# A change to a kernel

A Trainium2 kernel in Tile. Each change is traced through the code before it is run; then its result is given, and at the end why.

## The inputs

From the reference program:

~~~python
D_MODEL = 1024
BATCH = 1
SEQ = 256
DEPTH = 2
DEC_BATCH = 8
DEC_SEQ = 1
PAST_LEN = 256
PAGE_SIZE = 128
N_A_LAYERS = DEPTH // 2
N_B_LAYERS = DEPTH - N_A_LAYERS
S5_GROUP = 16
S5_GROUPS = D_MODEL // S5_GROUP
S5_STATE = 64
DT_MIN = 1e-3
DT_MAX = 1e-1
D_FF = 4 * D_MODEL
HEAD_DIM = 64
N_Q_HEADS = D_MODEL // HEAD_DIM
N_KV_HEADS = 4
Q_PER_KV = N_Q_HEADS // N_KV_HEADS
N_BRANCH = 3
CMP_BLOCK = 32
SEL_BLOCK = 64
N_SEL = 16
WINDOW = 512
CMP_HIDDEN = 4 * HEAD_DIM
Q_BLOCK = 64
ROPE_THETA = 10000.0
RMS_EPS = 1e-6
FORCE_SCORE = 1e3
kernel_name = 's5_nsa_yoco_decoder_step'
~~~

The reference program's inputs, by name, type and shape:

~~~text
x_prompt: float32 [1, 256, 1024]
x_sample: float32 [8, 1, 1024]
cache_cmp_kv: float32 [20, 128, 2, 4, 64]
cache_slc_kv: float32 [20, 128, 2, 4, 64]
cache_win_kv: float32 [8, 256, 2, 4, 64]
state_s5: float32 [1, 8, 64, 64, 2]
page_table: int32 [8, 2]
norm_mix: float32 [2, 1024]
norm_mlp: float32 [2, 1024]
w_up: float32 [2, 1024, 4096]
w_down: float32 [2, 4096, 1024]
s5_a_re: float32 [1, 64, 64]
s5_a_im: float32 [1, 64, 64]
s5_log_dt: float32 [1, 64]
s5_b_re: float32 [1, 64, 64, 16]
s5_b_im: float32 [1, 64, 64, 16]
s5_c_re: float32 [1, 64, 16, 64]
s5_c_im: float32 [1, 64, 16, 64]
s5_d: float32 [1, 1024]
s5_w_glu: float32 [1, 1024, 2048]
kv_norm: float32 [1024]
w_kv: float32 [1024, 1536]
k_norm: float32 [3, 64]
cmp_pos: float32 [2, 32, 64]
cmp_w1: float32 [2, 2048, 256]
cmp_w2: float32 [2, 256, 64]
nsa_w_in: float32 [1, 1024, 1072]
q_norm: float32 [1, 64]
nsa_w_o: float32 [1, 1024, 1024]
~~~

## The kernel

This version passes the check below. Parts that the changes do not touch are left out, as marked.

~~~python
import math
from contextlib import ExitStack
import numpy as np
import concourse.bass as bass
import concourse.tile as tile
from concourse import mybir
from concourse.masks import make_identity
NEG = -1e30
def _rope_tab(pos):
    f = np.power(np.float32(10000.0), -np.arange(32, dtype=np.float32) / np.float32(32)).astype(np.float32)
    a = np.asarray(pos, np.float32)[:, None] * f[None]
    c, s = np.cos(a), np.sin(a)
    return np.concatenate([c, c], 1), np.concatenate([-s, s], 1)
def shape_constants():
    p = np.arange(128)
    d = {}
    d["mask4"] = (p[:, None] // 32 == np.arange(4)[None]) * 1.0
    d["tri"] = np.where(p[None, :] <= p[:, None], 0.0, NEG)
    d["bone"] = (p[:, None] // 64 == p[None, :] // 64) / 64.0
    rot = np.zeros((128, 128))
    for m in range(128):
        if m % 64 < 32:
# ... lines 23 to 30 left out
    d["cs256"] = np.stack([np.tile(c[0], 2), np.tile(np.abs(s[0]) * np.sign(s[0][63] if s[0][63] else 1), 2)], 1)
    d["cs256"][:, 1] = np.tile(np.concatenate([s[0][32:], s[0][32:]]), 2)
# ... lines 33 to 58 left out
def small_constants():
    p = np.arange(128)
    t = p % 64 // 16
    return np.concatenate([t[:, None] == t[None], p[:, None] == 16 * np.arange(4)[None],
                           p[:, None] % 16 == np.arange(16)[None],
                           (p // 16 % 2)[:, None] == np.arange(2)[None]], 1).astype(np.float32)
# ... lines 65 to 67 left out
AF = mybir.ActivationFunctionType
ALU = mybir.AluOpType
AX = mybir.AxisListType
PSUM = bass.MemoryType.PSUM
PI = math.pi
EPS = 1e-6
NT = 264
class Ctx:
    pass
def mult(eng, out, a, b):
    eng.tensor_tensor(out, a, b, ALU.mult)
EXPC = (0.4999999403953552, 0.16666419804096222, 0.04166772961616516, 0.008374846540391445, 0.0013859227765351534)
def exp_acc(nc, pool, out, x, shape):
    V = nc.vector
    t, k, r, q = (pool.tile(shape, F32, tag=f"ex{i}", name=f"ex{i}") for i in range(4))
    s2 = pool.tile(shape, I32, tag="ex4", name="ex4")
# ... lines 84 to 93 left out
def rsqrt_steps(nc, pool, out, v, shape, bufs=None):
    V = nc.vector
    y = pool.tile(shape, F32, tag="rs0", name="rs0", bufs=bufs)
    a = pool.tile(shape, F32, tag="rs1", name="rs1", bufs=bufs)
    s = pool.tile(shape, I32, tag="rs2", name="rs2", bufs=bufs)
# ... lines 99 to 109 left out
def rsqrt_bits(nc, pool, out, v, shape, bufs=None):
    for _ in rsqrt_steps(nc, pool, out, v, shape, bufs):
        pass
def together(a, b, nb=1):
    for _ in a:
        for _ in range(nb):
            next(b, None)
    for _ in b:
        pass
F = dict(n=2, o=7, q=4, r=5)
def s5_stage(K, filler):
    nc, A, O = K.nc, K.A, K.O
    ident, ps = K.ident, K.ps
    V, S, G = nc.vector, nc.scalar, nc.gpsimd
    p, sm, tp = K.s5p, K.s5s, K.s5t
    TT = V.tensor_tensor
    def e8(shape, name, dt=F32):
        return K.e8.tile(shape, dt, tag="e8", name=name)
    tl = sm.tile([128, 1], F32, name="tl")
    S.activation(tl, K.ones[:, 0:1], AF.Sin)
    al = sm.tile([128, 3, 32], F32, name="al")
    nc.sync.dma_start(al, A["s5_al"])
    K.ptab = sm.tile([1, 16], I32, name="ptab")
    nc.sync.dma_start(K.ptab, A["page_table"])
    Bl = p.tile([128, 2, 2, 16, 16], F32, name="Bl")
    gB = p.tile([128, 2, 16, 16], F32, name="gB")
    nc.scalar.dma_start(Bl, A["s5_b"])
    nc.scalar.dma_start(gB, A["s5_gain"])
    K.fs = fs = e8([128, 2336], "fs")
# ... lines 139 to 141 left out
    Cl = p.tile([128, 2, 2, 16, 16], F32, name="Cl")
    nc.scalar.dma_start(Cl, A["s5_c"])
    U = e8([128, 2, 8, 2, 73], "U")
# ... lines 145 to 153 left out
    Bb = p.tile([128, 2, 16, 32], F32, name="Bb")
    V.memset(Bb, 0.0)
    Fb = p.tile([128, 4, 2, 16, 32], F32, name="Fb")
    def zero(t, n):
        S.activation(t, K.ones[:, 0:1].to_broadcast([128, n]), AF.Copy, scale=0.0)
# ... lines 159 to 162 left out
    dt = sm.tile([128, 32], F32, name="dt")
    exp_acc(nc, sm, dt, al[:, 2], [128, 32])
    ad = sm.tile([128, 2, 32], F32, name="ad")
    TT(ad, al[:, 0:2], dt.unsqueeze(1).to_broadcast([128, 2, 32]), ALU.mult)
    ard, aid = ad[:, 0], ad[:, 1]
    kf = sm.tile([128, 32], F32, name="kf")
    MAGIC = 12582912.0
    V.tensor_scalar(kf, aid, 1.0 / (2 * PI), MAGIC, ALU.mult, ALU.add)
    V.tensor_scalar(kf, kf, MAGIC, None, ALU.subtract)
    rs = sm.tile([128, 2, 32], F32, name="rs")
# ... lines 173 to 179 left out
    PIF = 3.1415925
    V.tensor_scalar(r, r, PIF, -PIF, ALU.min, ALU.max)
    sc = sm.tile([128, 2, 32], F32, name="sc")
# ... lines 183 to 185 left out
    mag = sm.tile([128, 32], F32, name="mag")
    exp_acc(nc, sm, mag, ard, [128, 32])
    den = sm.tile([128, 32], F32, name="den")
    t0 = sm.tile([128, 32], F32, name="t0")
    t1 = sm.tile([128, 32], F32, name="t1")
    am1 = sm.tile([128, 32], F32, name="am1")
# ... lines 192 to 195 left out
    def table(n, name):
        return tuple(sm.tile([128, n, 2, 2, 16], F32, name=f"{name}{i}") for i in "xrq")
    def swapped(x):
        return x[:, :, :, ::-1]
    def as_mult(T, a, b, act=False):
        x, r_, q_ = (t[:, a:b].rearrange("p k h r s -> p (k h) r s") for t in T)
        n = 2 * (b - a)
        re = x[:, :, 0:1].to_broadcast([128, n, 2, 16])
        if act:
            S.activation(r_, re, AF.Copy)
            S.activation(q_[:, :, 0], x[:, :, 1], AF.Copy, scale=-1.0)
            S.activation(q_[:, :, 1], x[:, :, 1], AF.Copy)
        else:
            V.tensor_copy(r_, re)
            V.tensor_scalar(q_[:, :, 0], x[:, :, 1], -1.0, None, ALU.mult)
            V.tensor_copy(q_[:, :, 1], x[:, :, 1])
    def tmul(T, o, a, y, n):
        x, r_, q_ = T
        w = sm.tile([128, n, 2, 2, 16], F32, tag="tw", name="tw")
        TT(x[:, o:o + n], x[:, a:a + n], r_[:, y:y + 1].to_broadcast([128, n, 2, 2, 16]), ALU.mult)
        TT(w, swapped(x)[:, a:a + n], q_[:, y:y + 1].to_broadcast([128, n, 2, 2, 16]), ALU.mult)
        TT(x[:, o:o + n], x[:, o:o + n], w, ALU.add)
    PT = PX, PR, PQ = table(5, "p")
# ... lines 219 to 223 left out
    t2 = sm.tile([128, 32], F32, name="t2")
# ... lines 225 to 231 left out
    ZR = sm.tile([128, 2, 2, 16], F32, name="ZR")
    ZQ = sm.tile([128, 2, 2, 16], F32, name="ZQ")
# ... lines 234 to 246 left out
    CQ = sm.tile([128, 4, 2, 2, 16], F32, name="CQ")
# ... lines 248 to 252 left out
    def gain(h):
        TT(Bl[:, h], Bl[:, h], gB[:, h].unsqueeze(1).to_broadcast([128, 2, 16, 16]), ALU.mult)
    def big(shape):
        n = int(np.prod(shape[1:]))
        return tp.tile([128, 2048], F32, tag="big", name="big")[:, 0:n]
    def powers_in(h):
        E[h] = e8([128, 2, 16, 4, 16], f"E{h}")
        e3[h] = p.tile([128, 2, 16, 16], F32, tag="e3", name="e3")
# ... lines 261 to 272 left out
    def bbar_block(h):
        for b in range(2):
            hs = slice(64 * b, 64 * b + 64)
            S.activation(Bb[hs, :, :, 16 * b:16 * b + 16], e3[h][hs], AF.Copy)
    def transpose_in(h):
        ET[h] = e8([128, 8, 2, 128], f"ET{h}")
        ETf = ET[h].rearrange("p q r x -> p (q r) x")
        for i in range(0, 16, 4):
            pt = ps("tr")
            for j in range(4):
                q, ri = (i + j) // 2, (i + j) % 2
                nc.tensor.transpose(pt[:, 128 * j:128 * j + 128],
                                    E[h][:, ri, 2 * q:2 * q + 2].rearrange("p a t c -> p (a t c)"), ident)
            S.activation(ETf[:, i:i + 4], pt[:, 0:512].rearrange("p (n x) -> p n x", x=128), AF.Copy)
    St = K.e16.tile([128, 2, 32, 73], F32, tag="e16", name="St")
# ... lines 288 to 308 left out
    def powers_out(h):
        Fc[h] = e8([128, 4, 2, 16, 16], f"Fc{h}")
        sh = [128, 4, 2, 16, 16]
        kb = lambda x: x[:, 1:5, h].unsqueeze(4).to_broadcast(sh)
        TT(Fc[h], Cl[:, h].unsqueeze(1).to_broadcast(sh), kb(PR), ALU.mult)
        w = big(sh).rearrange("p (k r s c) -> p k r s c", k=4, r=2, c=16)
        TT(w, Cl[:, h, ::-1].unsqueeze(1).to_broadcast(sh), kb(PQ), ALU.mult)
        TT(Fc[h], Fc[h], w, ALU.add)
    def expand(h, a, n):
        for b in range(2):
            hs = slice(64 * b, 64 * b + 64)
            S.activation(Fb[hs, :, :, a:a + n, 16 * b:16 * b + 16].rearrange("p k r s c -> p (k r) s c"),
                         Fc[h][hs, :, :, a:a + n].rearrange("p k r s c -> p (k r) s c"), AF.Copy)
    Kb = [None, None]
    dgn = sm.tile([128, 8], F32, name="dgn")
    dsk = sm.tile([128, 8, 16], F32, name="dsk")
# ... lines 325 to 345 left out
    SX = sm.tile([128, 9, 3, 32], F32, name="sx")
    def scan_tables():
        hs2 = lambda t: t.rearrange("p (h s) -> p h s", h=2)
        V.tensor_copy(hs2(SX[:, 1, 1]), PX[:, 4, :, 0])
        V.tensor_copy(hs2(SX[:, 1, 2]), PQ[:, 4, :, 0])
        V.tensor_copy(hs2(SX[:, 1, 0]), PX[:, 4, :, 1])
        for o, n in ((2, 1), (3, 2), (5, 4)):
            x, y = SX[:, o:o + n, 1:3], o - 1
            w = sm.tile([128, 4, 2, 32], F32, tag="tw", name="sw")[:, 0:n]
            TT(x, SX[:, 1:1 + n, 1:3], SX[:, y:y + 1, 1:2].to_broadcast([128, n, 2, 32]), ALU.mult)
            TT(w, SX[:, 1:1 + n, 2:0:-1], SX[:, y:y + 1, 0:3:2].to_broadcast([128, n, 2, 32]), ALU.mult)
            TT(x, x, w, ALU.add)
            V.tensor_scalar(SX[:, o:o + n, 0], SX[:, o:o + n, 2], -1.0, None, ALU.mult)
    def step(dst, src, n, i):
        sh = [128, 2, 32, n]
        w = tp.tile([128, 2048], F32, tag="big", name="big")
        a, b_ = (w[:, 512 * i:512 * i + 512].rearrange("p (r s n) -> p r s n", r=2, n=8)[:, :, :, 0:n] for i in range(2))
        x, o = St[:, :, :, src:src + n], St[:, :, :, dst:dst + n]
        TT(a, x, SX[:, i, 1:2].to_broadcast([128, 2, 32]).unsqueeze(3).to_broadcast(sh), ALU.mult)
        TT(b_, x[:, ::-1], SX[:, i, 0:3:2].unsqueeze(3).to_broadcast(sh), ALU.mult)
        TT(o, o, a, ALU.add)
        TT(o, o, b_, ALU.add)
    def up():
        for i in range(1, 7):
            step(16 + 8 * i, 8 + 8 * i, 8, 1)
        step(9, 64, 7, 1)
    def carry():
        for s in range(1, 7):
            step(9 + s, 8 + s, 1, 8)
    def down(s0, n):
        sl = slice(s0, s0 + n)
        for r_ in (0, 1):
            for rev in (0, 1):
                w = big([128, n, 7, 7]).rearrange("p (s i x) -> p s i x", i=7, x=7)
                c = St[:, r_ ^ rev, sl, 9:16].unsqueeze(2).to_broadcast([128, n, 7, 7])
                m = SX[:, 1:8, 2 * r_ if rev else 1, sl].rearrange("p i s -> p s i").unsqueeze(3).to_broadcast([128, n, 7, 7])
                o = St[:, r_, sl, 16:72].rearrange("p s (i x) -> p s i x", x=8)[:, :, :, 1:8]
                TT(w, c, m, ALU.mult)
                TT(o, o, w, ALU.add)
    yh, yl = [None], [None]
    def conv(ft, py):
        for d in range(4):
            nc.tensor.matmul(py[:, 8 + 64 * d if d else 0:NT], Kb[ft // 4][:, ft % 4, d],
                             xh[:, ft, 8 if d else 0:NT - 64 * d], start=(d == 0), stop=False)
    def from_states(ft, py):
        for t in range(4):
            for ri in range(2):
                for qd in range(4):
                    sl = 4 * (ft % 4) + qd
                    c0 = 8 if t else 0
                    nc.tensor.matmul(py[32 * qd:32 * qd + 32, c0 + 64 * t:72 + 64 * t], Fb[:, t, ri, sl],
                                     St[:, ri, 16 * (ft // 4) + sl, c0:72], start=False, stop=(t == 3 and ri == 1))
        ge = tp.tile([128, NT], F32, tag="ge", name="ge", bufs=2)
        S.activation(ge, py[:, 0:NT], AF.Gelu_apprx_tanh)
        S.activation(yh[0][:, ft], ge, AF.Copy)
        return ge
# ... lines 402 to 405 left out
    vm = sm.tile([128, 73], F32, name="vm")
    V.tensor_reduce(vm, pm[:, 0:511].rearrange("p (k n) -> p n k", k=7), AX.X, ALU.add)
    V.tensor_scalar(vm, vm, 1.0 / 1024, EPS, ALU.mult, ALU.add)
    rB = sm.tile([128, 73], F32, name="rB")
    rsqrt_bits(nc, sm, rB, vm, [128, 73])
    def scaled(h):
        u = U[:, h].rearrange("p q b n -> p (q b) n")
        TT(u, u, rB.unsqueeze(1).to_broadcast([128, 16, 73]), ALU.mult)
# ... lines 414 to 422 left out
    rb = sm.tile([128, NT], F32, name="rb")
# ... lines 424 to 446 left out
    for ft in range(6):
# ... lines 448 to 450 left out
    for ft in (6, 7):
# ... lines 452 to 454 left out
    def rests(fts):
        for ft in fts:
            TT(yl[0][:, ft], ges[ft], yh[0][:, ft].bitcast(F32), ALU.subtract)
# ... lines 458 to 462 left out
        for ft in range(s0 // 4, (s0 + n) // 4):
# ... lines 464 to 472 left out
    def finals():
# ... lines 474 to 485 left out
        X = fs[:, 1536:1632].rearrange("p (k s) -> p k s", k=3)
# ... lines 487 to 491 left out
        V.tensor_scalar(fin[:, 1], fin[:, 1], -1.0, None, ALU.mult)
        nc.sync.dma_start(O["s5_prompt"], fs[:, 1888:1952])
        yield
    K.finals = finals()
    filler(1000)
    return yh[0], yl[0]
def wload(K, src):
    raw = K.wr.tile([128, 8, 128], F32, tag="raw", name="raw")
    K.nc.sync.dma_start(raw, src)
    return raw
def wsplit(K, raw, n=8, parts=None):
    nc = K.nc
    for c in range(0, n, 4):
        h = K.wh.tile([128, 4, 128], F32R, tag="wh", name="wh")
        l = K.wh.tile([128, 4, 128], F32R, tag="wl", name="wl")
        for cols, src in parts or [(slice(0, 128), raw)]:
            nc.scalar.activation(h[:, :, cols], src[:, c:c + 4], AF.Copy)
            nc.vector.tensor_tensor(l[:, :, cols], src[:, c:c + 4], h[:, :, cols].bitcast(F32), ALU.subtract)
        for k in range(4):
            yield c + k, h[:, k], l[:, k]
def mm3(nc, out, wh, wl, xh, xl, start, stop):
    nc.tensor.matmul(out, wh, xh, start=start, stop=False)
    nc.tensor.matmul(out, wh, xl, start=False, stop=False)
    nc.tensor.matmul(out, wl, xh, start=False, stop=stop)
def split_x(K, src, h, l, g=None):
    nc = K.nc
    if g is None:
        nc.scalar.activation(h, src, AF.Copy)
        nc.vector.tensor_tensor(l, src, h.bitcast(F32), ALU.subtract)
    else:
        nc.scalar.activation(h, src, AF.Copy, scale=g)
        nc.vector.scalar_tensor_tensor(l, src, g, h.bitcast(F32), ALU.mult, ALU.subtract)
class Norm:
    def __init__(self, K):
        self.K = K
        self.acc = K.act.tile([128, NT], F32, tag="nacc", name="nacc")
        self.n = 0
    def add(self, x):
        nc, K = self.K.nc, self.K
        if self.n == 0:
            nc.scalar.activation(self.acc, x, AF.Square)
        else:
            sq = K.tmp.tile([128, NT], F32, tag="t", name="sq")
            nc.scalar.activation(sq, x, AF.Square)
            nc.gpsimd.tensor_tensor(self.acc, self.acc, sq, ALU.add)
        self.n += 1
    def meansq(self):
        nc, K = self.K.nc, self.K
        pt = K.ps("tr")
        nc.tensor.matmul(pt[:, 0:NT], K.ones, self.acc, start=True, stop=True)
        v = K.act.tile([128, NT], F32, tag="nv", name="nv")
        nc.vector.tensor_scalar(v, pt[:, 0:NT], 1.0 / 1024, EPS, ALU.mult, ALU.add)
        return v
def glu(K, gh, gl, xp, x, on_tile):
    nc = K.nc
    wv = K.A["s5_w_glu"]
    for m in range(8):
        pts = []
        for i in (1, 0):
            raw = wload(K, wv[i, m])
            pt = K.ps("mm")
            pts.append(pt)
            for k, h, l in wsplit(K, raw):
                mm3(nc, pt[:, 0:NT], h, l, gh[:, k], gl[:, k], k == 0, k == 7)
            if i == 1:
                sg = K.tmp.tile([128, NT], F32, tag="t", name="sg")
                nc.scalar.activation(sg, pt[:, 0:NT], AF.Sigmoid)
        z = K.tmp.tile([128, NT], F32, tag="t", name="z")
# ... lines 560 to 565 left out
def mlp(K, layer, xh, xl, norm, x, on_tile, side):
    nc = K.nc
    wu, wd = K.A["w_up"][layer], K.A["w_down"][layer]
    hh = [K.hid.tile([128, 8, NT], F32R, tag=f"hh{i}", name=f"hh{i}") for i in range(4)]
    hl = [K.hid.tile([128, 8, NT], F32R, tag=f"hl{i}", name=f"hl{i}") for i in range(4)]
    for m in range(32):
        raw = wload(K, wu[m])
        pt = K.ps("mm")
        for k, h, l in wsplit(K, raw):
            mm3(nc, pt[:, 0:NT], h, l, xh[:, k], xl[:, k], k == 0, k == 7)
        r = K.tmp.tile([128, NT], F32, tag="t", name="r")
        nc.scalar.activation(r, pt[:, 0:NT], AF.Relu)
        a = K.tmp.tile([128, NT], F32, tag="t", name="a")
        nc.vector.tensor_tensor(a, r, r, ALU.mult)
        split_x(K, a, hh[m // 8][:, m % 8], hl[m // 8][:, m % 8])
        if m == 0:
            r2 = norm.meansq()
            nc.vector.reciprocal(r2, r2)
        side(m)
    for m in range(8):
        pt = K.ps("mm")
        for q in range(4):
            raw = wload(K, wd[m, q])
            for k, h, l in wsplit(K, raw):
                mm3(nc, pt[:, 0:NT], h, l, hh[q][:, k], hl[q][:, k],
                    q + k == 0, q == 3 and k == 7)
        z = K.tmp.tile([128, NT], F32, tag="t", name="z")
# ... lines 593 to 595 left out
NP = 'm'
PDP = ()
PDA = ()
CPA = (0,)
PO = 'po'
NEG = -1e30
NPOOL = 20
def e8(K, shape, name, dt=F32):
    return K.e8.tile(shape, dt, tag="e8", name=name)
def comp_loads(K):
    nc = K.nc
    c = K.cp
    K.w2 = c.tile([128, 4, 64], F32, name="w2")
    nc.sync.dma_start(K.w2, K.A["cmp_w2"].rearrange("(x p) e -> p x e", p=128))
    K.gk = c.tile([128, 4, 64], F32, name="gk")
    nc.sync.dma_start(K.gk.rearrange("p a d -> p (a d)"), K.A["gains"].broadcast_to((128, 256)))
def comp_setup(K):
    nc = K.nc
    c = K.cp
    nc.gpsimd.tensor_scalar(K.gk[:, 3], K.gk[:, 3], 0.125, None, ALU.mult)
    K.ccT = c.tile([128, 2, 64], F32, name="ccT")
    rope_tables(K, K.ccT[:, 0], K.ccT[:, 1], K.cst("ccC"), K.cst("ccS"), 0)
    K.bias = c.tile([128, 4], F32, name="cbias")
    K.vcs = c.tile([128, 2, 64], F32, name="vcs")
    K.kcT = c.tile([128, 2, 64], F32, name="kcT")
def rope_tables(K, T1, T2, c, s, gi):
    g = K.gk[:, gi]
    G = K.nc.gpsimd
    G.tensor_tensor(T1, c, g, ALU.mult)
    G.tensor_tensor(T2[:, 0:32], s[:, 0:32], g[:, 32:64], ALU.mult)
    G.tensor_tensor(T2[:, 32:64], s[:, 32:64], g[:, 0:32], ALU.mult)
def comp_norm(K, pool, out, src, n):
    nc, V = K.nc, K.nc.vector
    sq = pool.tile([n, 64], F32, tag="cn", name="csq", bufs=3)
    ss = pool.tile([n, 1], F32, tag="cs1", name="css", bufs=2)
    nc.scalar.activation(sq, src, AF.Square, accum_out=ss)
    V.tensor_scalar(ss, ss, 1.0 / 64, EPS, ALU.mult, ALU.add)
    ri = pool.tile([n, 1], F32, tag="cs1", name="cri", bufs=2)
    rsqrt_bits(nc, pool, ri, ss, [n, 1])
    y = pool.tile([n, 64], F32, tag="cn", name="cy", bufs=3)
    t = pool.tile([n, 64], F32, tag="cn", name="ct", bufs=3)
# ... lines 637 to 641 left out
def sample_compress(K):
    nc = K.nc
    S, V, G = nc.scalar, nc.vector, nc.gpsimd
    K.pages = [nc.sync.value_load(K.ptab[0:1, i:i + 1]) for i in range(16)]
    w1v = K.A["cmp_w1"]
    def load(s, hf):
        blk = K.fil.tile([128, 17, 8, 16], F32, tag="blk", name="blk", bufs=3)
        f = lambda t: t.rearrange("p l x -> p (l x)")
        for pg in range(16):
            nc.sync.dma_start(f(blk[:, pg]), K.A["cache_cmp"][s, hf, bass.ds(K.pages[pg], 1)].rearrange("o p x -> (o p) x"))
        nc.sync.dma_start(f(blk[:, 16]), K.A["cmp_pos"][s, hf])
        return blk
    def load_w(s, lc):
        w = K.wr.tile([128, 4, 256], F32, tag="raw", name="w1")
        nc.sync.dma_start(w, w1v[s][:, 4 * lc:4 * lc + 4])
        return w
    w = {(0, lc): load_w(0, lc) for lc in range(2)}
    blk = {(0, 0): load(0, 0)}
    yield
    blk[0, 1] = load(0, 1)
    for lc in (2, 3):
        w[0, lc] = load_w(0, lc)
    yield
    comp_loads(K)
    blk[1, 0] = load(1, 0)
    yield
    for s in range(2):
        pts = [K.ps("fl"), K.ps("fl")]
        for lc in range(4):
            for l in range(4):
                for hf in range(2):
                    ll = 4 * lc + l
                    nc.tensor.matmul(pts[hf][:, 0:272], w[s, lc][:, l, 128 * hf:128 * hf + 128], blk[s, lc // 2][:, :, ll % 8],
                                     start=(ll == 0), stop=(ll == 15))
                if l == 1:
                    yield
            if s == 0:
                w[1, lc] = load_w(1, lc)
            if s == 0 and lc == 1:
                blk[1, 1] = load(1, 1)
            yield
        if s == 0:
            comp_setup(K)
            K.chid = e8(K, [128, 2, 2, 256], "chid")
        for hf in range(2):
            bi = K.bias[:, 2 * s + hf:2 * s + hf + 1]
# ... lines 688 to 690 left out
def comp_tail(K):
    nc = K.nc
    for bh in range(2):
# ... lines 694 to 699 left out
        kc = K.ld.tile([128, 64], F32, tag="cn", name="kc", bufs=3)
# ... lines 701 to 707 left out
def sample_keys(K):
    nc = K.nc
    S, V, G = nc.scalar, nc.vector, nc.gpsimd
    yield from comp_tail(K)
    K.KTs = [e8(K, [128, 2, 2, 522], f"KTs{i}") for i in range(4)]
    for b in range(8):
        kt = K.KTs[b // 2][:, b % 2]
        G.tensor_copy(kt[:, :, 0:8], K.kcT[:, :, 8 * b:8 * b + 8])
        for pg in range(2):
            nc.sync.dma_start(kt[:, :, 8 + 128 * pg:136 + 128 * pg], K.A["slc_kT"][bass.ds(K.pages[2 * b + pg], 1)]
                              .rearrange("o p g t -> (o p) g t"))
        nc.sync.dma_start(kt[:, :, 265:521], K.A["win_kT"][b])
        yield
def attn_tables(K):
    nc = K.nc
    K.gvec = K.tb.tile([128, 4], F32, name="gvec")
    nc.scalar.dma_start(K.gvec, K.A["gain_cols"])
    nc.vector.tensor_scalar(K.gvec[:, 3:4], K.gvec[:, 3:4], 0.125, None, ALU.mult)
    K.triR = K.tb.tile([128, 128], F32R, name="triR")
    nc.vector.tensor_copy(K.triR, K.cst("tri"))
    K.identR = K.tb.tile([128, 128], F32R, name="identR")
    nc.vector.tensor_copy(K.identR, K.ident)
    K.T = {}
    for nm, gi in (("slc", 1), ("win", 2), ("q", 3)):
        t1, t2 = (K.tb.tile([128, 2, 64], F32, name=f"T{i}{nm}") for i in range(2))
# ... lines 733 to 735 left out
        K.T[nm] = (t1, t2)
def kv_setup(K):
    at = K.at
    K.sK = at.tile([128, 12, 8], F32, name="sK")
    K.KTp = at.tile([128, 2, 2, 256], F32, name="KTp")
    K.Vp = at.tile([128, 2, 2, 256], F32, name="Vp")
    K.vnew = at.tile([8, 2, 256], F32, name="vnew")
    K.Qbd = at.tile([128, 8, 2, 32], F32, name="Qbd")
    K.nc.gpsimd.memset(K.Qbd, 0.0)
    K.kv, K.done = {}, {}
def token_scales(K, norm):
    nc, V = K.nc, K.nc.vector
    at, ak = K.at, K.ak
# ... lines 749 to 753 left out
    vt = ak.tile([128, 3], F32, name="vt")
# ... lines 755 to 757 left out
    K.rt = at.tile([128, 3], F32, name="rt")
    rsqrt_bits(nc, ak, K.rt, vt, [128, 3])
    K.et = at.tile([128, 2], F32, name="et")
    V.tensor_scalar(K.et, vt[:, 0:2], EPS, None, ALU.mult)
    K.es = at.tile([128, 8], F32, name="es")
    V.tensor_scalar(K.es, vx[:, 0:8], EPS, None, ALU.mult)
    pr = K.ps("tr")
    for i, (n, o) in enumerate(((128, 8), (128, 136), (8, 0))):
        dg = ak.tile([128, 128], F32, tag="dg", name="dg", bufs=2)
        V.tensor_scalar(dg[0:n, 0:n], K.ident[0:n, 0:n], K.rt[0:n, i:i + 1], None, ALU.mult)
        nc.tensor.matmul(pr[:, o:o + n], K.ones[0:n], dg[0:n, 0:n], start=True, stop=True)
    K.rstd = at.tile([128, NT], F32, name="rstd")
    nc.scalar.activation(K.rstd, pr[:, 0:NT], AF.Copy)
def kv_dense(K, br, xh, xl, queue, side):
    nc = K.nc
    wv = K.A["w_kv"]
    kv = K.kv[br] = K.ak.tile([128, 4, NT], F32, tag="kv", name="kv", bufs=3)
    for j in range(4):
        raw = wload(K, wv[4 * br + j])
        pt = K.ps("mm")
        for k, h, l in wsplit(K, raw):
            mm3(nc, pt[:, 0:NT], h, l, xh[:, k], xl[:, k], k == 0, k == 7)
        nc.scalar.activation(kv[:, j], pt[:, 0:NT], AF.Copy)
        K.done[br] = j + 1
        if br > 0 and j == 1:
            queue.append(kv_post(K, br))
        side()
def kv_scale(K):
    kv = K.kv[0]
    K.nc.vector.tensor_tensor(kv, kv, K.rstd.unsqueeze(1).to_broadcast([128, 4, NT]), ALU.mult)
def token_major(K, tag, tiles):
    pt = K.ps(tag)
    for qt in range(2):
        for j in range(2):
            o = 256 * qt + 128 * j
            K.nc.tensor.transpose(pt[:, o:o + 128], tiles[:, j, 8 + 128 * qt:136 + 128 * qt], K.ident)
    return pt.rearrange("p (q x) -> p q x", q=2)
def feature_major(K, tag, out, src):
    pt = K.ps(tag)
    for j in range(2):
        for qt in range(2):
            o = 256 * j + 128 * qt
            K.nc.tensor.transpose(pt[:, o:o + 128], src[:, qt, 128 * j:128 * j + 128], K.ident)
    K.nc.scalar.activation(out, pt.rearrange("p (j t) -> p j t", j=2), AF.Copy)
def kv_post(K, br):
    nc = K.nc
    S, V, G = nc.scalar, nc.vector, nc.gpsimd
    kv, nm = K.kv[br], ("cmp", "slc", "win")[br]
    if br == 0:
        nc.sync.dma_start(K.O["cmp_kv"], kv)
        yield
        return
    tm = K.ak.tile([128, 2, 512], F32, tag="tmk", name="tm", bufs=2)
# ... lines 811 to 820 left out
    G.tensor_copy(K.Vp[:, :, br - 1], tm[:, :, 256:512])
    nc.sync.dma_start(K.O[f"{nm}_kv_prompt"].rearrange("(q p) x -> p q x", q=2), tm)
    yield
    ps8 = K.ps("tr")
# ... lines 825 to 828 left out
def norm_rope(K, out, src, T):
    nc = K.nc
    S, V, G = nc.scalar, nc.vector, nc.gpsimd
    aq = K.aq
    h4 = lambda t: t.rearrange("p q (h d) -> p q h d", d=64)
    ss = aq.tile([128, 2, 4], F32, tag="tss", name="ss", bufs=3)
    t = aq.tile([128, 2, 256], F32, tag="tsq", name="t", bufs=2)
# ... lines 836 to 844 left out
    ri = aq.tile([128, 2, 4], F32, tag="tri", name="ri", bufs=3)
    rsqrt_bits(nc, aq, ri, ss, [128, 2, 4], 3)
    (G if "m" in NP else V).tensor_tensor(h4(out), h4(out), ri.unsqueeze(3).to_broadcast([128, 2, 4, 64]), ALU.mult)
def prompt_blocks(K, kv, s):
    nc = K.nc
    for gp in range(2):
        for g2 in range(2):
            for l in range(2):
                src = kv[64 * g2:64 * g2 + 64, 2 * s + gp, 8:NT].rearrange("p (n t l) -> p l n t", n=8, l=2)[:, l]
                dst = K.blkP[64 * l:64 * l + 64, s].rearrange("p t (n g) -> p g n t", g=4)[:, 2 * gp + g2]
                if l == 0:
                    nc.scalar.activation(dst, src, AF.Copy)
                else:
                    nc.vector.tensor_copy(dst, src)
def compress_weights(K):
    w1v = K.A["cmp_w1"]
    K.w1p = [e8(K, [128, 2, 4, 256], f"w1p{i}") for i in range(2)]
    for lc in range(4):
        K.nc.sync.dma_start(K.w1p[lc // 2][:, lc % 2], w1v[0][:, 4 * lc:4 * lc + 4])
def prompt_compress(K):
    nc = K.nc
    S, V, G = nc.scalar, nc.vector, nc.gpsimd
    at, ak = K.at, K.ak
    w1v = K.A["cmp_w1"]
    hid = ak.tile([128, 2, 2, 32], F32, name="hidP")
    K.blkP = ak.tile([128, 2, 16, 32], F32, tag="QT", name="blkP", bufs=1)
    for s in range(2):
        prompt_blocks(K, K.kv[0], s)
        if s == 1:
            yield
        pt = K.ps(PO)
        for lc in range(4):
            if s == 0:
                w = K.w1p[lc // 2][:, lc % 2]
            else:
                w = K.wr.tile([128, 4, 256], F32, tag="raw", name="w1")
                nc.sync.dma_start(w, w1v[s][:, 4 * lc:4 * lc + 4])
            for l in range(4):
                nc.tensor.matmul(pt[32 * l:32 * l + 32, 0:256], K.blkP[:, s, 4 * lc + l], w[:, l],
                                 start=(lc == 0), stop=(lc == 3))
            yield
        part = ak.tile([128, 256], F32, tag="part", name="part", bufs=1)
        S.activation(part, pt[:, 0:256], AF.Copy)
        ph = K.ps(PO)
        for hf in range(2):
            nc.tensor.matmul(ph[:, 32 * hf:32 * hf + 32], part[:, 128 * hf:128 * hf + 128], K.cst("selq"),
                             start=True, stop=True)
            S.activation(hid[:, s, hf], ph[:, 32 * hf:32 * hf + 32], AF.Gelu_apprx_tanh,
                         bias=K.bias[:, 2 * s + hf:2 * s + hf + 1])
    yield
    pc = K.ps(PO)
    for s in range(2):
        for hf in range(2):
            nc.tensor.matmul(pc[0:32, 64 * s:64 * s + 64], hid[:, s, hf], K.w2[:, 2 * s + hf],
                             start=(hf == 0), stop=(hf == 1))
    vc = ak.tile([32, 64], F32, name="vcp")
    V.tensor_copy(vc, pc[0:32, 64:128])
    kc = ak.tile([32, 64], F32, tag="cn", name="kcp", bufs=3)
    comp_norm(K, ak, kc, pc[0:32, 0:64], 32)
    yield
    K.kcb = at.tile([128, 2, 16], F32, name="kcb")
    G.memset(K.kcb, 0.0)
    pk = K.ps(PO)
    nc.tensor.transpose(pk[0:64, 0:32], kc, K.ident[0:32, 0:32])
    for g in range(4):
        S.activation(K.kcb[64 * (g % 2):64 * (g % 2) + 64, g // 2, 8 * (g % 2):8 * (g % 2) + 8],
                     pk[0:64, 0:32].rearrange("d (x g) -> d g x", g=4)[:, g], AF.Copy)
    pr = K.ps(PO)
    for gp in range(2):
        nc.tensor.matmul(pr[0:64, 64 * gp:64 * gp + 64], K.cst("selrep")[0:32, 64 * gp:64 * gp + 64], vc,
                         start=True, stop=True)
    K.vcm = at.tile([64, 2, 8, 64], F32, name="vcm")
    for gp in range(2):
        V.tensor_tensor(K.vcm[:, gp], pr[0:64, 64 * gp:64 * gp + 64].unsqueeze(1).to_broadcast([64, 8, 64]),
                        K.cst("mcv")[0:64].unsqueeze(2).to_broadcast([64, 8, 64]), ALU.mult)
    yield
def gates(K, xh, xl):
    nc = K.nc
    S, V, G = nc.scalar, nc.vector, nc.gpsimd
    at, ak = K.at, K.ak
    raw = K.wr.tile([128, 8, 48], F32, tag="raw", name="wg")
    nc.sync.dma_start(raw, K.A["w_gate"])
    pt = K.ps("mm")
    for k, h, l in wsplit(K, raw, parts=[(slice(0, 48), raw)]):
        mm3(nc, pt[0:48, 0:NT], h[:, 0:48], l[:, 0:48], xh[:, k], xl[:, k], k == 0, k == 7)
    g = ak.tile([48, NT], F32, name="gT")
    V.tensor_tensor(g, pt[0:48, 0:NT], K.rstd[0:48], ALU.mult)
    S.activation(g, g, AF.Sigmoid)
    S.activation(ak.tile([1, 1], F32, name="tle"), g[0:1, 0:1], AF.Exp)
    K.gp = at.tile([128, 2, 16, 3], F32, name="gp")
# ... lines 935 to 938 left out
    K.gs = at.tile([128, 2, 3], F32, name="gs")
    pg = K.ps("tr")
    for bh in range(2):
        lt = ak.tile([48, 4, 32], F32, tag="pct", name="glt", bufs=1)
# ... lines 943 to 947 left out
def q_dense(K, xh, xl, gp, queue):
    nc = K.nc
    S, V, G = nc.scalar, nc.vector, nc.gpsimd
    wv = K.A["w_q"][gp]
    for rp in range(2):
        for r in range(2):
            raw = wload(K, wv[2 * rp + r])
            pt = K.ps("mm")
            for k, h, l in wsplit(K, raw):
                mm3(nc, pt[:, 0:NT], h, l, xh[:, k], xl[:, k], k == 0, k == 7)
            S.activation(K.qr[gp][:, 2 * rp + r], pt[:, 0:NT], AF.Copy)
            if r == 1:
                G.tensor_copy(K.sK[:, 4 + 4 * gp + 2 * rp:6 + 4 * gp + 2 * rp], K.qr[gp][:, 2 * rp:2 * rp + 2, 0:8])
                queue.append(q_post(K, gp, rp))
            yield
def q_post(K, gp, rp):
    tag = "mm" if gp else "tr"
    r = slice(2 * rp, 2 * rp + 2)
    y = K.aq.tile([128, 2, 256], F32, tag="qn", name="qn", bufs=2)
    norm_rope(K, y, token_major(K, tag, K.qr[gp][:, r]), K.T["q"])
    yield
    feature_major(K, tag, K.QT[:, 4 * gp + 2 * rp:4 * gp + 2 * rp + 2], y)
    yield
def prompt_attn(K, oh, ol, side):
    nc = K.nc
    S, V, G = nc.scalar, nc.vector, nc.gpsimd
    aa = K.aa
    pcts = {}
    def cmp_branch(gp):
        cS = aa.tile([128, 2, 8, 8], F32, tag="cS", name="cS", bufs=1)
# ... lines 978 to 986 left out
        m = aa.tile([128, 2, 8], F32, tag="cm", name="cm", bufs=2)
# ... lines 988 to 991 left out
        dn = aa.tile([128, 2, 8], F32, tag="cd", name="cd", bufs=2)
# ... lines 993 to 1003 left out
        pcts[gp] = aa.tile([64, 256], F32, tag="pct", name="pct", bufs=2)
# ... lines 1005 to 1024 left out
    def softmax(gp, rp, u, banks):
        n = 4 if u == 0 else 2
        L = 512 // n
        out = []
        for g2 in range(2):
            head = (2 * gp + g2) * 4 + 2 * rp + max(u - 1, 0)
            sv = banks[g2].rearrange("p (n k) -> p n k", n=n)
            nm = aa.tile([128, n], F32, tag="nm", name="nm", bufs=6)
            den = aa.tile([128, n], F32, tag="den", name="den", bufs=6)
            P = aa.tile([128, 522], F32, tag="P", name="P", bufs=4)[:, 0:512].rearrange("p (n k) -> p n k", n=n)
# ... lines 1035 to 1044 left out
            else:
                (G if (u > 0, g2) in PDP else V).tensor_tensor(P, P, den.unsqueeze(2).to_broadcast([128, n, L]), ALU.mult)
            out.append(P)
        return out
    def transposed(gp, rp, u, Ps, PTs):
# ... lines 1050 to 1064 left out
    def values(gp, r, PT):
        po = K.ps(PO)
        nc.tensor.matmul(po[:, 0:256], K.vcm[:, gp, 2 * r:2 * r + 2].rearrange("p a d -> p (a d)"), pcts[gp],
                         start=True, stop=False)
        for br in range(2):
            for kt in range(2):
                for g2 in range(2):
                    g = 2 * gp + g2
                    rhs = PT[:, g2, br, 0:256] if kt == 0 else PT[:, g2, br, 256:384]
                    nc.tensor.matmul(po[64 * g2:64 * g2 + 64, 128 * kt:256], K.Vp[:, kt, br, 64 * g:64 * g + 64], rhs,
                                     start=False, stop=(br == 1 and kt == 1))
        split_x(K, po[:, 0:256], oh[:, 4 * gp + r, 8:NT], ol[:, 4 * gp + r, 8:NT])
    units = [(gp, rp, u) for gp in range(2) for rp in range(2) for u in range(3)]
    sc, sm = {}, {}
    n = len(units)
    cmp_branch(0)
    for i in range(n + 2):
# ... lines 1082 to 1085 left out
        if i >= 2:
            gp, rp, u = units[i - 2]
            if u == 0:
                PTs = [aa.tile([128, 2, 2, 384], F32, tag="PT", name="PT", bufs=3) for _ in range(2)]
# ... lines 1090 to 1093 left out
def rsqrt_pool(nc, pool, out, v, shape):
    G = nc.gpsimd
    y = pool.tile(shape, F32, tag="rs0", name="rs0")
    a = pool.tile(shape, F32, tag="rs1", name="rs1")
    s = pool.tile(shape, I32, tag="rs2", name="rs2")
    nc.vector.tensor_scalar(s, v.bitcast(I32), 1, None, ALU.logical_shift_right)
    nc.vector.tensor_scalar(y.bitcast(I32), s, -1.0, float(0x5F3759DF), ALU.mult, ALU.add)
    for i in range(3):
        G.tensor_tensor(a, y, y, ALU.mult)
        G.tensor_tensor(a, a, v, ALU.mult)
        G.tensor_scalar(a, a, -0.5, 1.5, ALU.mult, ALU.add)
        G.tensor_tensor(out if i == 2 else y, a, y, ALU.mult)
def sample_qk(K):
    nc = K.nc
    S, V, G = nc.scalar, nc.vector, nc.gpsimd
    at, ak = K.at, K.aa
    f = lambda t: t.rearrange("p a b -> p (a b)")
    sq = ak.tile([128, 12, 8], F32, name="ssq")
# ... lines 1112 to 1114 left out
    v = ak.tile([128, 4, 8, 4], F32, tag="pe", name="sv", bufs=1).rearrange("p a b c -> p (a b c)")[:, 0:96]
    V.tensor_tensor(v.rearrange("p (a b) -> p a b", b=8), pt[:, 0:96].rearrange("p (a b) -> p a b", b=8),
                    K.es.unsqueeze(1).to_broadcast([128, 12, 8]), ALU.add)
    ri = ak.tile([128, 96], F32, name="sri")
# ... lines 1119 to 1127 left out
    sR = at.tile([128, 12, 8], F32, name="sR")
# ... lines 1129 to 1131 left out
    for i in range(4):
        for br in range(2):
            G.tensor_copy(K.KTs[i][:, :, :, 264 + 257 * br].rearrange("p b g -> p g b"),
                          sR[:, 2 * br:2 * br + 2, 2 * i:2 * i + 2])
    nc.sync.dma_start(K.O["new_k"], sR[:, 0:4])
    nc.sync.dma_start(K.O["new_v"], K.vnew)
    for gp in range(2):
        for g2 in range(2):
# ... lines 1140 to 1142 left out
def load_values(K, bh):
    nc = K.nc
    t = [e8(K, [128, 4, 2, 256], f"vr{bh}{br}") for br in range(bh == 0, 2)]
    if bh == 0:
        t = [K.vr0.rearrange("p k n -> p (k n)")[:, 0:2048].rearrange("p (b g x) -> p b g x", b=4, g=2)] + t
    for b4 in range(4):
        b = 4 * bh + b4
        for pg in range(2):
            nc.sync.dma_start(t[0][:, b4, pg], K.A["slc_v"][bass.ds(K.pages[2 * b + pg], 1)]
                              .rearrange("o t x -> (o t) x"))
        nc.sync.dma_start(t[1][:, b4], K.A["cache_win_kv"][b, :, 256:512].rearrange("(g t) x -> t g x", t=128))
    return t
def sample_attn(K, oh, ol):
    nc = K.nc
    S, V, G = nc.scalar, nc.vector, nc.gpsimd
    aa = K.aa
    os = aa.tile([128, 8, 8], F32, name="os")
    vr = {0: load_values(K, 0)}
    for bh in range(2):
# ... lines 1162 to 1171 left out
        P = aa.tile([128, 522], F32, tag="sP", name="sP", bufs=1)
        m = aa.tile([128, 3], F32, tag="sm", name="sm", bufs=2)
        den = aa.tile([128, 3], F32, tag="sden", name="sden", bufs=2)
# ... lines 1175 to 1184 left out
        pe = aa.tile([128, 4, 8, 4], F32, tag="pe", name="pe", bufs=1)
# ... lines 1186 to 1188 left out
        pn = aa.tile([128, 2, 8], F32, tag="pn", name="pn", bufs=1)
# ... lines 1190 to 1195 left out
        pts = [K.tmp.tile([128, NT], F32, tag="t", name="pts") for _ in range(2)]
# ... lines 1197 to 1203 left out
        ptx = aa.tile([128, 3, 128], F32, tag="ptx", name="ptx", bufs=1)
# ... lines 1205 to 1217 left out
        t = K.tmp.tile([128, NT], F32, tag="t", name="so")[:, 0:256].rearrange("p (g d) -> p g d", g=4)
        V.tensor_tensor(t, po[:, 0:256].rearrange("p (g d) -> p g d", g=4),
                        K.cst("maskg").unsqueeze(2).to_broadcast([128, 4, 64]), ALU.mult)
        o = aa.tile([128, 64], F32, tag="so2", name="so2", bufs=1)
# ... lines 1222 to 1231 left out
        yield
    split_x(K, os, oh[:, :, 0:8], ol[:, :, 0:8])
def out_proj(K, oh, ol, x, split, on_tile):
    nc = K.nc
    wv = K.A["nsa_w_o"]
    def part(m, gps):
        n = 4 * len(gps)
        raw = K.wr.tile([128, n, 128], F32, tag="raw", name="raw")
        nc.sync.dma_start(raw, wv[m][:, 4 * gps[0]:4 * gps[0] + n])
        pt = K.ps("mm")
        for k, h, l in wsplit(K, raw, n):
            kk = 4 * gps[0] + k
            mm3(nc, pt[:, 0:NT], h, l, oh[:, kk], ol[:, kk], k == 0, k == n - 1)
        nc.vector.tensor_tensor(x[:, m], x[:, m], pt[:, 0:NT], ALU.add)
        if gps[-1] == 1:
            on_tile(m)
# ... lines 1248 to 1251 left out
def one(f, *a):
    f(*a)
    yield
def build(ctx, tc, A, O):
    nc = tc.nc
    K = Ctx()
    K.nc, K.tc, K.A, K.O = nc, tc, A, O
    _, off = shape_constants()
    cp = K.cp = ctx.enter_context(tc.tile_pool(name="cp", bufs=1))
    phase = ExitStack()
    pools = {}
    def psum(ctx, name, bufs):
        pool = ctx.enter_context(tc.tile_pool(name=name, bufs=1, space=PSUM))
        for tag in bufs:
            pools[tag] = pool, bufs[tag], tag
    K.ps = lambda tag: pools[tag][0].tile([128, 512], F32, tag=pools[tag][2], name="ps_" + tag, bufs=pools[tag][1])
# ... lines 1268 to 1270 left out
    ctile = cp.tile([128, wid], F32, name="cst")
    K.cst = lambda n: ctile[:, off[n][0]:off[n][1]]
    K.ident, K.mask4 = cp.tile([128, 128], F32, name="ident"), K.cst("mask4")
    make_identity(nc, K.ident)
    K.ones = cp.tile([128, 128], F32, name="ones")
    nc.vector.memset(K.ones, 1.0)
    K.vec = cp.tile([128, 198], F32, name="vec")
    K.e8 = ctx.enter_context(tc.tile_pool(name="e8", bufs=E8N))
    K.e16 = ctx.enter_context(tc.tile_pool(name="e16", bufs=1))
    def pair(a, b, dt):
        t = K.e16.tile([128, 2, 2336], dt, tag="e16", name=a + b)
        return [t[:, i, 0:2112].rearrange("p (k n) -> p k n", n=NT) for i in range(2)]
    K.wr = ctx.enter_context(tc.tile_pool(name="wr", bufs=4))
    K.load_cst = lambda: nc.sync.dma_start(ctile, A["cst"])
    ft = lambda dt, name: e8(K, [128, 8, NT], name, dt)
    K.wh = ctx.enter_context(tc.tile_pool(name="wh", bufs=4))
    with ExitStack() as es:
        K.fil = es.enter_context(tc.tile_pool(name="fil", bufs=1))
        K.s5p = es.enter_context(tc.tile_pool(name="s5", bufs=1))
        K.s5s = es.enter_context(tc.tile_pool(name="s5s", bufs=1))
        K.s5t = es.enter_context(tc.tile_pool(name="s5t", bufs=1))
        es.enter_context(tc.manual_schedule())
        steps = sample_compress(K)
        def filler(n):
            for _ in range(n):
                next(steps, None)
        gh, gl = s5_stage(K, filler)
    K.act = ctx.enter_context(tc.tile_pool(name="act", bufs=1))
    K.tmp = ctx.enter_context(tc.tile_pool(name="tmp", bufs=6))
    K.tb = ctx.enter_context(tc.tile_pool(name="tb", bufs=1))
    x = ft(F32, "x")
    xh, xl = pair("xh", "xl", F32R)
    n1 = Norm(K)
    def on1(m):
        split_x(K, x[:, m], xh[:, m], xl[:, m], K.vec[:, 16 + m:17 + m])
        n1.add(x[:, m])
        if m > 0:
            with after(nc.vector):
                next(K.finals, None)
    def after(eng):
        return tc.issue_after([i for i in nc.cur_bb.bb.instructions if i.engine == eng.engine][-1])
    with tc.issue_after(K.last_scan):
        glu(K, gh, gl, K.xp, x, on1)
    with ExitStack() as es:
        K.hid = es.enter_context(tc.tile_pool(name="hid", bufs=1))
        kh, kl = pair("kh", "kl", F32R)
        n2 = Norm(K)
        def on2(m):
            split_x(K, x[:, m], kh[:, m], kl[:, m], K.vec[:, 32 + m:33 + m])
            n2.add(x[:, m])
            if m == 1:
                compress_weights(K)
            with after(nc.sync):
                nc.sync.dma_start(O["win_old"][m], A["cache_win_kv"][m, 1:256])
        K.ld = es.enter_context(tc.tile_pool(name="ld", bufs=2))
        keys = sample_keys(K)
        def side(m):
            if m < 4 or m % 2 == 0:
                next(keys, None)
            if m == 10:
                with after(nc.gpsimd), after(nc.vector):
                    attn_tables(K)
# ... lines 1333 to 1336 left out
    with ExitStack() as es:
        K.at = es.enter_context(tc.tile_pool(name="at", bufs=1))
        K.aq = es.enter_context(tc.tile_pool(name="aq", bufs=1))
        K.QT = K.at.tile([128, 8, 256], F32, name="QT")
        with ExitStack() as ek:
            K.ak = ek.enter_context(tc.tile_pool(name="ak", bufs=1))
            kv_setup(K)
            queue, comp, qs = [], [], []
            def steps_of(plan):
                it = iter(plan)
                def step():
                    while queue and next(queue[0], "end") == "end":
                        queue.pop(0)
                    for c in next(it, ""):
                        next((comp if c == "c" else qs)[0], None)
                return step
            def split_q():
                K.qh, K.ql = ft(F32R, "qh"), ft(F32R, "ql")
                for m in range(8):
                    split_x(K, x[:, m], K.qh[:, m], K.ql[:, m], K.vec[:, 8 + m:9 + m])
                    yield
            qs.append(split_q())
            def step_0():
                if not K.kv.get("scales"):
                    K.kv["scales"] = True
                    token_scales(K, n2)
            kv_dense(K, 0, kh, kl, queue, step_0)
            kv_scale(K)
            queue.append(kv_post(K, 0))
            comp.append(prompt_compress(K))
            step = steps_of(PLAN)
            kv_dense(K, 1, kh, kl, queue, step)
            K.qr = {0: K.ak.tile([128, 4, NT], F32, tag="kv", name="qr0", bufs=3)}
            def do_kv2():
                kv_dense(K, 2, kh, kl, queue, step)
            def do_q0():
                for _ in q_dense(K, K.qh, K.ql, 0, queue):
                    step()
            for f in (do_kv2, do_q0) if KVQ else (do_q0, do_kv2):
                f()
            gates(K, K.qh, K.ql)
            step()
            qr1, K.vr0 = pair("qr1", "vr0", F32)
            K.qr[1] = qr1[:, 0:4]
            queue1 = []
            q1 = q_dense(K, K.qh, K.ql, 1, queue1)
            for i in range(Q1):
                next(q1)
                step()
            while queue:
                step()
            for _ in comp[0]:
                pass
        oh, ol = ft(F32R, "oh"), ft(F32R, "ol")
        with ExitStack() as ek:
            K.aa = ek.enter_context(tc.tile_pool(name="aa", bufs=1))
            steps = {"s": one(sample_qk, K), "a": sample_attn(K, oh, ol)}
            def side(i, cmp_branch):
                steps.setdefault("d", one(cmp_branch, 1))
                for c in SIDE.get(i, ""):
                    if c == "q":
                        with after(nc.tensor):
                            next(q1, None)
                    else:
                        next(steps[c] if c in steps else queue1[int(c)], None)
            prompt_attn(K, oh, ol, side)
            for _ in q1:
                pass
            for g in queue1 + [steps[c] for c in "dsa"]:
                for _ in g:
                    pass
        yh, yl = ft(F32R, "yh"), ft(F32R, "yl")
        n3 = Norm(K)
        def on3(m):
            split_x(K, x[:, m], yh[:, m], yl[:, m], K.vec[:, 24 + m:25 + m])
            n3.add(x[:, m])
        out_proj(K, oh, ol, x, SPLIT, on3)
    with ExitStack() as es:
        K.hid = es.enter_context(tc.tile_pool(name="hid", bufs=1))
        def on4(m):
            nc.sync.dma_start(O["y"][m], x[:, m])
        mlp(K, 1, yh, yl, n3, x, on4, lambda m: None)
E8N = 7
PSC = dict(fl=2, tr=3)
PSA = dict(mm=3)
PSB = dict(sc=2,po=1)
SIDE = {0: "0", 1: "q0", 2: "1s", 3: "1", 4: "ad", 5: "aa", 6: "aa", 7: "aa", 8: "aa", 9: "aa", 10: "a"}
Q1 = 3
KVQ = 0
PLAN = ('cccc', 'qqq', 'qqq', 'qq', '', 'c', 'c', 'c', 'c', 'c', '', 'c', 'c', 'c', 'c', 'c')
SPLIT = 3
_OUTS = (("y", (8, 128, 264)), ("cmp_kv", (128, 4, 264)), ("slc_kv_prompt", (256, 512)), ("win_kv_prompt", (256, 512)),
         ("win_old", (8, 255, 512)), ("new_k", (128, 4, 8)), ("new_v", (8, 2, 256)),
         ("s5_prompt", (128, 64)), ("s5_sample", (128, 512)))
def tiles(w, k=8):
    K_, M = w.shape
    return w.reshape(K_ // (128 * k), k, 128, M // 128, 128).transpose(3, 0, 2, 1, 4)
def inputs_of(x):
# ... lines 1435 to 1454 left out
    return dict(
# ... lines 1456 to 1471 left out
        cmp_pos=np.repeat(pos[..., None], 16, -1).reshape(2, 2, 128, 128),
        cmp_w1=x["cmp_w1"].reshape(2, 16, 128, 256).transpose(0, 2, 1, 3),
        cmp_w2=x["cmp_w2"].reshape(512, 64), cst=shape_constants()[0])
def outputs_of(r):
# ... lines 1476 to 1487 left out
def kernel(**inputs):
# ... lines 1489 to 1492 left out
    ins, A, O = {}, {}, {}
    for n, a in arr.items():
        a = np.ascontiguousarray(a)
        ins[n + "_in"] = a
        A[n] = nc.dram_tensor(n + "_in", a.shape, mybir.dt.from_np(a.dtype), kind="ExternalInput").ap()
    for n, s in _OUTS:
        O[n] = nc.dram_tensor(n + "_out", s, F32, kind="ExternalOutput").ap()
# ... lines 1500 to 1505 left out
~~~

## The check

Each version is built for the chip and then run in the instruction-level simulator with its race detector on. The run must end, and the outputs must be finite and agree with the reference within bounds. A version can fail by a data race, a semaphore race, a deadlock, NaN or inf, wrong values, a read of memory that it has not written, or a refusal by the build. The simulator fills memory that was never written with NaN and refuses most reads of bytes that still belong to an earlier tile. Tile gives a tile its slot at its first write; tiles of one tag take their slots in the order in which the code first writes them, while other ready work may be reordered; a deadlock over slots is found when the kernel is built. The race detector takes semaphore waits and drains, with what follows from them, as order. Queue order serves between TensorE's matmuls and transposes, except in the row-tile case below; on another engine it does not order a compute instruction's write after an earlier compute instruction's read, whatever the distance. It also counts as data races, when nothing orders them, two engines on one PSUM bank and 32-partition quadrant, reads included; two matmuls from different row tiles of one tiling mode into one bank and quadrant; and two Pool instructions in which different Q7 cores both read or both write the same 16 partitions, the cores being counted from each operand's start partition. A wait on an engine's compute instruction covers its earlier compute instructions. Most reads of SBUF or PSUM bytes last written under another tensor's name are refused, padding included.

## Change 1, to the kernel above

~~~diff
--- before.py
+++ after.py
@@ -1315,9 +1315,11 @@
         K.hid = es.enter_context(tc.tile_pool(name="hid", bufs=1))
         kh, kl = pair("kh", "kl", F32R)
         n2 = Norm(K)
+        K.qh, K.ql = ft(F32R, "qh"), ft(F32R, "ql")
         def on2(m):
             split_x(K, x[:, m], kh[:, m], kl[:, m], K.vec[:, 32 + m:33 + m])
             n2.add(x[:, m])
+            split_x(K, x[:, m], K.qh[:, m], K.ql[:, m], K.vec[:, 8 + m:9 + m])
             if m == 1:
                 compress_weights(K)
             with after(nc.sync):
@@ -1341,21 +1343,15 @@
         with ExitStack() as ek:
             K.ak = ek.enter_context(tc.tile_pool(name="ak", bufs=1))
             kv_setup(K)
-            queue, comp, qs = [], [], []
+            queue, comp = [], []
             def steps_of(plan):
                 it = iter(plan)
                 def step():
                     while queue and next(queue[0], "end") == "end":
                         queue.pop(0)
-                    for c in next(it, ""):
-                        next((comp if c == "c" else qs)[0], None)
+                    for _ in range(next(it, 0)):
+                        next(comp[0], None)
                 return step
-            def split_q():
-                K.qh, K.ql = ft(F32R, "qh"), ft(F32R, "ql")
-                for m in range(8):
-                    split_x(K, x[:, m], K.qh[:, m], K.ql[:, m], K.vec[:, 8 + m:9 + m])
-                    yield
-            qs.append(split_q())
             def step_0():
                 if not K.kv.get("scales"):
                     K.kv["scales"] = True
@@ -1423,7 +1419,7 @@
 SIDE = {0: "0", 1: "q0", 2: "1s", 3: "1", 4: "ad", 5: "aa", 6: "aa", 7: "aa", 8: "aa", 9: "aa", 10: "a"}
 Q1 = 3
 KVQ = 0
-PLAN = ('cccc', 'qqq', 'qqq', 'qq', '', 'c', 'c', 'c', 'c', 'c', '', 'c', 'c', 'c', 'c', 'c')
+PLAN = (4, 0, 0, 0, 0, 1, 1, 1, 1, 1, 0, 1, 1, 1, 1, 1)
 SPLIT = 3
 _OUTS = (("y", (8, 128, 264)), ("cmp_kv", (128, 4, 264)), ("slc_kv_prompt", (256, 512)), ("win_kv_prompt", (256, 512)),
          ("win_old", (8, 255, 512)), ("new_k", (128, 4, 8)), ("new_v", (8, 2, 256)),
~~~

### Trace

1. The diff, in order.
 - Phase of `mlp` layer 0: `K.qh, K.ql = ft(F32R, ...)` moves here. These are two tiles of pool `e8`, tag `e8`, 8*264*4 = 8448 bytes per partition each.
 - `on2(m)`: adds `split_x(K, x[:, m], K.qh[:, m], K.ql[:, m], K.vec[:, 8 + m:9 + m])`, one ScalarE and one VectorE instruction per m.
 - Attention phase: removes `split_q` and `qs`; the plan in `step()` now advances only `comp[0]`, by a count.
 - `PLAN`: strings become counts. 'cccc' becomes 4, each 'q' group becomes 0, and each 'c' becomes 1 at the same index.

2. The added operands. `split_x` with `g` runs `activation(h, src, AF.Copy, scale=g)` and `scalar_tensor_tensor(l, src, g, h.bitcast(F32), ...)`. It is the same call that `on2` already makes for kh and kl, with another column of `K.vec`. Columns 8..15 lie inside [128,198]. Everything is in SBUF and starts at partition 0, so quadrants match. This is legal.

3. The values. Is `x[:, m]` final when qh is taken from it? `on2` reads the same `x[:, m]` for kh and for `n2.add`, so the tile is meant to be complete there, though the line in `mlp` that calls `on_tile` is left out. The removed `split_q` read x after the mlp. The next printed write to `x[:, m]` is in `out_proj`. The values would agree.

4. The plan. `steps_of` is used by `kv_dense(K, 1, ...)` with four `side()` calls (indices 0..3), `do_q0` with four steps (4..7), `do_kv2` with four (8..11), then `step()` after `gates` (12) and three in the Q1 loop (13..15). `KVQ = 0` puts q0 first. `comp` is appended before `step` is built, so `comp[0]` exists. The advances of comp are unchanged.

5. The pool count, since the new tiles live earlier. `E8N = 7`, so tag `e8` has seven slots, given at first write in code order. Which e8 tiles are live when the down projection of layer 0 starts?
 - `x`: written in `glu`, read up to `nc.sync.dma_start(O["y"][m], x[:, m])` at the very end. One slot.
 - `K.KTs`: `[e8(K, [128, 2, 2, 522], ...) for i in range(4)]`, written in `sample_keys`. `side(m)` advances keys at m = 0..3 and each even m from 4 to 30, which is 18 calls. The number of yields in `comp_tail` is partly left out; the eight yields of the b loop follow it. `sample_qk` still writes their columns 264 and 521 (`G.tensor_copy(K.KTs[i][:, :, :, 264 + 257 * br]...`) in the attention phase, so all four stay live until then. Four slots.
 - The S5 tiles, chid, gh and gl can only add to this.
 That is five slots at least, leaving two.

6. Before the change, `compress_weights` at m == 1 takes those two: `K.w1p = [e8(K, [128, 2, 4, 256], ...) for i in range(2)]`. The sum is 7. Then 'cccc' traces the s = 0 half of `prompt_compress`, which holds the only reads of `K.w1p`, and only after that does 'qqq' start `split_q`, whose first writes take the two slots that w1p gives back. So seven is exactly enough in the old order.

7. After the change, down-loop m = 0: `on2(0)` calls `split_x` into `K.qh[:, 0]` and `K.ql[:, 0]`. These are the first writes of qh and ql. Slots held: x, KTs0..3, qh, ql = 7. At m = 1, `split_x` runs again and then `compress_weights(K)` traces the first DMA into `w1p0`. Tiles of a tag are first written in code order, so w1p0 comes after qh and ql and needs an eighth slot. w1p1 needs a ninth.

8. Can any of the seven be released before w1p0 is written? x cannot (step 5). The last reads of qh and ql are in `gates(K, K.qh, K.ql)` and in `q1 = q_dense(K, K.qh, K.ql, 1, queue1)`, three of whose steps run in the Q1 loop and the last in `prompt_attn`'s side or the loop after it. The question is whether the scheduler, which may move ready work past a blocked DMA, can run all of those without w1p.

9. Follow the blocked work. In `prompt_compress`, s = 0, `pt = K.ps(PO)` is first written by the matmul with `w = K.w1p[lc // 2][:, lc % 2]`, lc = 0, which reads w1p0, so it cannot run. `PSB = dict(sc=2,po=1)` gives tag po one buffer, so the s = 1 `pt` is also held: it is first written after the s = 0 `pt` and `ph`.

10. For s = 1 the weights go through `K.wr.tile([128, 4, 256], F32, tag="raw", name="w1")`, in a pool with bufs=4. By the plan, calls 1 to 4 of comp (index 0) cover s = 0, index 5 reaches the yield at s == 1, and indices 6, 7, 8, 9 trace the loads for lc = 0, 1, 2, 3. No source blocks those DMAs: each takes a raw slot in turn as earlier wloads finish. Each slot is then kept by its matmul into the held `pt`. Four such tiles fill all four slots.

11. The next raw tile in code order is the `wload` for `do_kv2`, j = 2 (index 9 comes after j = 1). Then come j = 3, `wg` in `gates`, and the four of q1. All have tag raw, none can get a slot, and none may overtake. So `gates` and `q_dense` for gp = 1 never run, and qh and ql are never released.

12. KTs: could `sample_attn` release one early? `sample_qk` reads `K.sK`, which q1 fills for its later columns, and tiles of q1 are stuck behind the raw tag. So no KTs slot returns either.

13. The cycle: w1p0 waits for a slot of qh, ql or KTs; their release waits for q1; q1 waits for a raw slot; the raw slots wait for matmuls into the po bank; and those wait for w1p0. It contains no timing. The left-out lines cannot remove a member, since every tile counted is created and read in printed lines.

14. Remaining places: the removal of `split_q` drops no explicit wait, as Tile makes the semaphores. The two new instructions per m add no PSUM access.

15. Weighing: values, operands and plan hold. The e8 tag needs nine tiles live at once with seven slots, and the cyclic wait is met on every schedule. Since a slot deadlock is found at the build, it would come before any simulated access. The forecast is a deadlock.

Verdict before the run: it deadlocks (chance of passing: 3 in 100).

### Result

The version deadlocked.

~~~text
DeadlockException: Deadlock detected!
Tile qr1vr0_5687 (needed by I-6185, InstDMACopy from kernel.py::1151) is waiting for a slot of tag 'e16' of pool 'e16' (bufs=1); all of that tag's slots are held by khkl_2034.
Tile w1p0_3802 (needed by I-3804, InstDMACopy from kernel.py::863) is waiting for a slot of tag 'e8' of pool 'e8' (bufs=7); all of that tag's slots are held by KTs0_2253, KTs1_2254, KTs2_2255, KTs3_2256, qh_2036, ql_2037, x_1370.
Tile raw_5502 (needed by I-5503, InstDMACopy from kernel.py::500) is waiting for a slot of tag 'raw' (without tag= or offset=, a tile's tag is its name) of pool 'wr' (bufs=4); all of that tag's slots are held by w1_5297, w1_5372, w1_5421, w1_5496.
If the tiles on a line above must be live at the same time, raise bufs= for their tag or give some of them another tag.
  line 1496, in kernel: with tile.TileContext(nc, schedule_with_timeline_sim=True) as tc:
~~~

## Trying a fix

Step 7 found it: `w1p0_3802` waits on `e8` (bufs=7), held by `x`, `qh`, `ql` and four `KTs`. Step 11 explains `raw_5502`; `qr1vr0_5687` waits downstream. The first half's weights need storage outside `e8`; the existing `raw` route adds no space.

~~~diff
--- before.py
+++ after.py
@@ -857,9 +857,4 @@
                 else:
                     nc.vector.tensor_copy(dst, src)
-def compress_weights(K):
-    w1v = K.A["cmp_w1"]
-    K.w1p = [e8(K, [128, 2, 4, 256], f"w1p{i}") for i in range(2)]
-    for lc in range(4):
-        K.nc.sync.dma_start(K.w1p[lc // 2][:, lc % 2], w1v[0][:, 4 * lc:4 * lc + 4])
 def prompt_compress(K):
     nc = K.nc
@@ -875,9 +870,6 @@
         pt = K.ps(PO)
         for lc in range(4):
-            if s == 0:
-                w = K.w1p[lc // 2][:, lc % 2]
-            else:
-                w = K.wr.tile([128, 4, 256], F32, tag="raw", name="w1")
-                nc.sync.dma_start(w, w1v[s][:, 4 * lc:4 * lc + 4])
+            w = K.wr.tile([128, 4, 256], F32, tag="raw", name="w1")
+            nc.sync.dma_start(w, w1v[s][:, 4 * lc:4 * lc + 4])
             for l in range(4):
                 nc.tensor.matmul(pt[32 * l:32 * l + 32, 0:256], K.blkP[:, s, 4 * lc + l], w[:, l],
@@ -1321,6 +1313,4 @@
             n2.add(x[:, m])
             split_x(K, x[:, m], K.qh[:, m], K.ql[:, m], K.vec[:, 8 + m:9 + m])
-            if m == 1:
-                compress_weights(K)
             with after(nc.sync):
                 nc.sync.dma_start(O["win_old"][m], A["cache_win_kv"][m, 1:256])
~~~

Tag `e8` then holds seven tiles until q1 ends, within its seven slots. Both halves of `prompt_compress` load 4096-byte `w1` tiles through `raw`, so no pool grows. The risk is four more tiles competing for four `raw` slots, but the first `po` matmuls depend on `blkP`, made from branch 0, and not on later weights, so the slots drain. A later hidden `e8` or scheduling conflict remains possible, though the order of `oh`, `ol` and the value tiles is unchanged. Chance of passing: 88 in 100.

The patched version passed the check.

The run confirms that the build finds slots for every tile and that the simulator accepts the order and the values; the patched version was not run on a chip. It cures the fault. It gives up the early load of the first half's weights during the down projection; these weights now pass through the four `raw` slots. A larger `E8N` is another place, at 9344 bytes per partition a slot, with the room for it not shown.

## Why change 1 failed

Tiles of one tag take their slots at first write, in code order, and a later one waits while all slots are held; the message applies this rule to each of its tags. In the kernel before the change, 'cccc' traced the reads of `K.w1p` before 'qqq' started `split_q`, so `qh` and `ql` could follow into the slots that the weights gave back. The new `PLAN` keeps the order of the compression steps and plays no part.

On a chip. The build stops while the instructions are being ordered, so no program exists and nothing reaches a chip.

The trace in hindsight. Steps 7 to 11 and the cycle of step 13 decided it. The message's wait in tag e16 is absent from the trace; it is not needed for the cycle.

Step 13 is false in "every tile counted is created and read in printed lines": no printed line reads `K.KTs`. Printed are its writes, the last in `sample_qk`. That these wait for q1 rests on the read of `K.sK` named in step 12, which no printed line of `sample_qk` shows either; the message confirms that KTs0 to KTs3 were still held. The write of x in `glu` (step 5) also sits in left-out lines.

Step 15 is too strong in "needs nine tiles live at once". `w1p0` is last read by the matmuls of lc = 1, which wait for nothing in `w1p1`, so `w1p1` could follow into its slot. The failure needs only the eighth tile, `w1p0`, and that is the one the message names.

Step 7 places `on2(0)` in the down loop, though the call to `on_tile` is left out; the holders fit it. The failing run stopped at the build and left the values of step 3 untested. The patched version keeps the moved `split_x` and passed, which bears them out.

To carry over. When a change moves a tile's first write earlier, count every live tile of its tag against `bufs` at that point. Then check whether the tiles that must be released depend on work waiting behind the blocked tile, through other tags too.
